# A change to a kernel

A Trainium2 kernel in raw Bass. Each change is traced through the code before it is run; then its result is given, and at the end why.

## The inputs

From the reference program:

~~~python
D_MODEL = 1024
BATCH = 1
SEQ = 256
DEPTH = 2
HEAD_DIM = 64
D_RNN = D_MODEL // 2
H_RNN = D_RNN // HEAD_DIM
RNN_BLOCK = D_RNN // H_RNN
CONV_W = 4
RG_C = 8.0
H_FOX = (D_MODEL // 2) // HEAD_DIM
FOX_W = H_FOX * HEAD_DIM
H_SB = D_MODEL // HEAD_DIM
SB_W = H_SB * HEAD_DIM
D_FF = 11 * D_MODEL // 4
Q_BLOCK = 128
RMS_EPS = 1e-6
N_EVEN = (DEPTH + 1) // 2
N_ODD = DEPTH // 2
HY_IN = 2 * D_RNN + 3 * FOX_W + H_FOX
HY_MIX = D_RNN + FOX_W
GRID_W = 64
CTX_LEN = 256
A_HEADS = 8
A_KV_HEADS = 2
A_WINDOW = 128
A_BLOCK = 128
B_HEADS = 8
NA_ROWS = 8
NA_COLS = 16
QA_W = A_HEADS * HEAD_DIM
KVA_W = A_KV_HEADS * HEAD_DIM
QKVB_W = B_HEADS * HEAD_DIM
EVEN_SPLITS = (QA_W, QA_W + KVA_W, QA_W + 2 * KVA_W, QA_W + 2 * KVA_W + QKVB_W, QA_W + 2 * KVA_W + 2 * QKVB_W)
EVEN_IN = QA_W + 2 * KVA_W + 3 * QKVB_W
EVEN_OUT = (A_HEADS + B_HEADS) * HEAD_DIM
C_HEADS = 16
C_Q_RANK = 384
C_KV_RANK = 256
C_NOPE = 64
C_ROPE = 32
C_V = 64
C_IN = C_Q_RANK + C_KV_RANK + C_ROPE
def setup_inputs(seed=0):
    out = dict(first_inputs(seed))
    for name, value in second_inputs(seed + 1).items():
        if name != "x":
            out[name + "_2"] = value
    return out
def setup_inputs(seed=0):
    import zlib
    import numpy as np
    out = dict(_drawn_inputs(seed))
    spreads = {}
    factors = {'rg_conv_b': 2.921,
     'rg_gate_b': 8.0,
     'fox_qk_norm': 4.707,
     'norm_mix_2': 8.0,
     'a_q_norm_2': 8.0,
     'a_k_norm_2': 8.0,
     'a_sink_2': 8.0,
     'b_q_norm_2': 8.0,
     'b_k_norm_2': 8.0,
     'b_rpb_2': 8.0,
     'o_qa_norm_2': 8.0,
     'o_kva_norm_2': 7.807,
     'o_qn_nope_2': 8.0,
     'o_qn_rope_2': 8.0,
     'o_kn_nope_2': 8.0,
     'o_kn_rope_2': 8.0}
    for name, (base, spread) in spreads.items():
        noise = np.random.default_rng([zlib.crc32(name.encode()), seed]).standard_normal(out[name].shape)
        drawn = base * np.exp(spread * noise) if base else spread * noise
        out[name] = jnp.asarray(drawn.astype(out[name].dtype))
    for name, factor in factors.items():
        out[name] = (out[name] * factor).astype(out[name].dtype)
    return out
~~~

## The kernel

This version passes the check below. Parts that the changes do not touch are left out, as marked.

~~~python
from contextlib import ExitStack
import numpy as np
import concourse.bass as bass
from concourse import mybir
ALU = mybir.AluOpType
ACT = mybir.ActivationFunctionType
F32 = mybir.dt.float32
F32R = mybir.dt.float32r
AX_X = mybir.AxisListType.X
P = 128
D = 1024
DC = D // P
T = 256
TJ = 2 * T
# ... lines 15 to 22 left out
SLOT = 16 * P
# ... lines 24 to 45 left out
def build(nc, ap):
    with ExitStack() as ctx:
        def sb(name, shape, dt=F32):
            return ctx.enter_context(nc.sbuf_tensor(name, shape, dt))
        def sem(name):
            return ctx.enter_context(nc.semaphore(name))
        x = sb("x_res", [P, DC, TJ])
        hh = sb("h_hi", [P, DC, TJ], F32R)
        hl = sb("h_lo", [P, DC, TJ], F32R)
        raw = [sb(f"raw{i}", [P, SLOT]) for i in range(2)]
        wh = [sb(f"w_hi{i}", [P, SLOT], F32R) for i in range(2)]
        wl = [sb(f"w_lo{i}", [P, SLOT], F32R) for i in range(2)]
        scr = sb("scratch", [P, 4096])
        small = sb("small", [P, 64])
        vecs = sb("vecs", [P, NV])
        base_c = sb("base_c", [P, 2 * P])
        mods = sb("mods", [P, 96, 2])
        gmod = sb("gmod", [P, 6, DC])
        cond_s = sb("cond_silu", [P, DC, 2])
        raw_a = sb("raw_ada", [P, SLOT])
        creg = sb("const_region", [P, 2720])
        ARENA = 4 * 16384
        at = int(nc.sbuf_usable_end) // 64 * 64 - ARENA - 64
# ... lines 69 to 74 stand in the diff
        class Carve:
            def __init__(self, tile):
                self.tile, self.n = tile, 0
            def __call__(self, *dims):
                w = 1
                for d in dims:
                    w *= d
                v = self.tile[:, self.n:self.n + w]
                self.n += w
                if len(dims) == 2:
                    v = v.rearrange("p (a b) -> p a b", a=dims[0])
                if len(dims) == 3:
                    v = v.rearrange("p (a b c) -> p a b c", a=dims[0], b=dims[1])
                return v
        cs = Carve(scr)
        s_buf, p_buf, pt_buf = cs(2, 512), cs(3, 512), cs(2, 512)
        row_t = cs(512)
# ... lines 92 to 112 left out
        e_qk, k_dup, a_v, b_v = ca(13, TJ), ca(2, TJ), ca(4, P), ca(4, 512)
# ... lines 114 to 122 left out
        m_q, m_k, m_v = cm(16, T), cm(16, TJ), cm(4, 1024)
        cd = Carve(creg)
        m_sel, m_bsel, cos_m, sin_m, rot_m = cd(16, 32), cd(16, MQ), cd(T), cd(T), cd(MR)
        NCM = cd.n
        cl5 = Carve(arena)
        lat_c, lat_kv = cl5(3, T), cl5(2, TJ)
        def vec(name, i=0, rows=P):
            return vecs[0:rows, VOFF[name] + i:VOFF[name] + i + 1]
        base_loaded = sem("base_loaded")
        phase_loaded = [sem(f"phase_loaded{i}") for i in range(4)]
        bias_loaded = sem("bias_loaded")
        raw_loaded = [sem("raw_loaded0"), sem("raw_loaded1")]
        ada_loaded = sem("ada_loaded")
        ada_done = sem("ada_done")
        ada_in = sem("ada_in")
        hi_ready = sem("hi_ready")
        lo_ready = sem("lo_ready")
        gemm_done = sem("gemm_done")
        bank_free = sem("bank_free")
# ... lines 142 to 147 stand in the diff
        to_pe = sem("to_pe")
        sq_ready, sq_used = sem("sq_ready"), sem("sq_used")
        small_done, small_free = sem("small_done"), sem("small_free")
        score_done, score_in = sem("score_done"), sem("score_in")
        exp_done, prob_ready = sem("exp_done"), sem("prob_ready")
        turn_done, turn_in = sem("turn_done"), sem("turn_in")
        pv_done, y_ready = sem("pv_done"), sem("y_ready")
        sb_z_done, sb_z_in, sb_e_done, sb_n_in = sem("sb_z_done"), sem("sb_z_in"), sem("sb_e_done"), sem("sb_n_in")
        sb_i_done, sb_i_in, sb_w_done, sb_o_done, sb_y = (sem("sb_i_done"), sem("sb_i_in"), sem("sb_w_done"),
                                                          sem("sb_o_done"), sem("sb_y"))
        krope_done = sem("krope_done")
        stored = sem("stored")
        def wait(eng, s, v):
            if isinstance(v, int) and v <= 0:
                return
            eng.wait_ge(s, v)
        def loop(eng, n, body, peel):
# ... lines 165 to 169 left out
        def pick(t, i, cols):
            if isinstance(i, int):
                return t[:, i, cols]
            return t[:, bass.ds(i, 1), cols].rearrange("p a b -> p (a b)")
        def flat(t, start, size):
            return t[:, start:start + size] if isinstance(start, int) else t[:, bass.ds(start, size)]
# ... lines 176 to 183 left out
        def fox_jobs():
            for h in range(8):
                r = slice(64 * (h % 2), 64 * (h % 2) + 64)
# ... lines 187 to 190 left out
        def even_jobs():
            for base in (0, T):
                for kind in "ab":
                    for h in range(8):
                        r = slice(64 * (h % 2), 64 * (h % 2) + 64)
                        c = h // 2
                        L = TJ if base == 0 else T
                        k0 = TJ - L
                        tiles = range(k0 // P, 4)
                        for t in range(2):
                            cols = slice(base + t * P, base + (t + 1) * P)
                            if kind == "a":
                                g = h // 4
                                yield dict(q=e_qk[r, c, cols], k=k_dup[r, g, k0:TJ], L=L, scale=HD ** -0.5,
# ... lines 205 to 207 left out
                            else:
                                yield dict(q=e_qk[r, 5 + c, cols], k=e_qk[r, 9 + c, k0:TJ], L=L, scale=HD ** -0.5,
# ... lines 210 to 212 left out
        def latent_jobs():
            for h in range(16):
                for t in range(2):
                    yield dict(q=m_q[0:MQ, h, t * P:(t + 1) * P], k=m_k[0:MQ, h, :], L=TJ, scale=MQ ** -0.5,
# ... lines 217 to 220 left out
        def _(sp):
# ... lines 222 to 225 left out
            for name, n, width in weight_plan():
                panels = ap["weights"][off:off + n * P * width].rearrange("(n p w) -> n p w", p=P, w=width)
                def load(j, s, base=p, panels=panels, width=width):
                    wait(sp, lo_ready, 2 * (base + j - 1))
                    src = panels[j] if isinstance(j, int) else panels[bass.ds(j, 1)].rearrange("n p w -> (n p) w")
                    sp.dma_start(raw[s][:, 0:width], src).then_inc(raw_loaded[s], 16)
                first = 2 if p == 0 else 0
                for j in range(first):
                    load(j, (p + j) % 2)
                pairs = (n - first) // 2
                def body(i, base=p, first=first, load=load):
                    for j in range(2):
                        load(2 * i + first + j, (base + j) % 2)
# ... lines 239 to 242 left out
            wait(sp, bank_free, FINAL_UNITS + 2)
# ... lines 244 to 246 left out
        def _(pool):
            def ada_load(k):
                wait(pool, ada_done, k)
                src = ap["ada"][k] if isinstance(k, int) else ap["ada"][bass.ds(k, 1)].rearrange("n p w -> (n p) w")
                pool.dma_start(raw_a[:], src).then_inc(ada_loaded, 16)
            def ada_loads(first, end):
                if first == 0:
                    ada_load(0)
                with pool.Fori(max(first, 1), end) as k:
                    ada_load(k)
            ada_loads(0, 12)
            pool.wait_ge(gemm_done, EV["hy_in"])
            pool.dma_start(arena[:, fc0:fc1], ap["fox_c"]).then_inc(phase_loaded[0], 16)
            ada_loads(12, 34)
            pool.wait_ge(gemm_done, EV["sb_in"])
# ... lines 262 to 264 left out
            pool.wait_ge(gemm_done, EV["e_in"])
# ... lines 266 to 270 left out
        def _(act):
            pos = Pos()
            def hi(s, turn, e, w):
                act.wait_ge(raw_loaded[s], 16 * turn)
                wait(act, gemm_done, e)
                for a in (slice(0, w // 2), slice(w // 2, w)):
                    nc.scalar.activation(wh[s][:, a], raw[s][:, a], ACT.Copy).then_inc(hi_ready, 1)
            def hi_next(rel, i, per_iter, e, w):
                base = pos.p + rel + 1
                if not isinstance(i, int) or base + per_iter * i <= LAST_PANEL:
                    hi(base % 2, base // 2 + i * (per_iter // 2) + 1, e, w)
            def stage(n, per_iter, ev, units, extra=None, peel=0, last=False, w=SLOT):
                def body(i, last_turn=False):
                    for j in range(per_iter):
                        at_end = last_turn and j == per_iter - 1
                        if not (at_end and last):
# ... lines 287 to 289 left out
                if last or w < SLOT:
# ... lines 291 to 297 left out
            def swiglu(i, j):
                act.wait_ge(gemm_done, pos.e + 2 * i + j + 1)
# ... lines 300 to 377 left out
            norm(TJ)
# ... lines 379 to 383 left out
            norm(TJ)
# ... lines 385 to 387 left out
            norm(TJ)
# ... lines 389 to 391 left out
            norm(TJ)
# ... lines 393 to 405 left out
            stage(4, 4, 1, 2, last=True)
        @block.vector
        def _(dve):
# ... lines 409 to 426 left out
            def lo(s, p, w):
                for n, a in enumerate((slice(0, w // 2), slice(w // 2, w))):
                    dve.wait_ge(hi_ready, 2 * p + n + 1)
                    V.tensor_tensor(wl[s][:, a], raw[s][:, a], wh[s][:, a].bitcast(F32),
                                    ALU.subtract).then_inc(lo_ready, 1)
            def stage(n, per_iter, ev, units, evac, peel=0, last=False, w=SLOT):
                def body(i, last_turn=False):
                    for j in range(per_iter):
                        at_end = last_turn and j == per_iter - 1
                        if not (at_end and last):
                            lo_next(j, i, per_iter, SLOT if at_end else w)
                        evac(i, j)
                if last or w < SLOT:
# ... lines 440 to 446 left out
            def freed(u):
                dve.wait_ge(bank_free, u + 3)
            def swiglu_evac():
                base = pos.n("fseq")
                tb, gb, ab = pos.n("tanh"), pos.n("g"), pos.n("ada", 11) - 11
                def evac(i, j):
                    u = pos.u + 2 * i + j
                    bank = (pos.u + j) % 2
                    dve.wait_ge(gemm_done, pos.e + 2 * i + j + 1)
                    dve.wait_ge(tanh_done, tb + 2 * i + j + 1)
                    fs = base + 4 * i + 2 * j
                    V.scalar_tensor_tensor(ffn_u[:], ffn_t[:, j, :], 1.0, psum[:, bank, 0:T], ALU.add,
                                           ALU.mult).then_inc(ffn_seq, 1)
                    dve.wait_ge(ffn_seq, fs + 1)
                    V.tensor_tensor(ffn_g[:], ffn_u[:], psum[:, bank, T:2 * T], ALU.mult).then_inc(bank_free, 1)
                    freed(u)
                    c = 2 * i + j
                    V.tensor_copy(flat(gh, c * T, T), ffn_g[:]).then_inc(ffn_seq, 1)
                    dve.wait_ge(ffn_seq, fs + 2)
                    V.tensor_tensor(flat(gl, c * T, T), ffn_g[:], flat(gh, c * T, T).bitcast(F32),
                                    ALU.subtract).then_inc(g_ready, 1)
                    dve.wait_ge(g_ready, gb + 2 * i + j + 1)
                    if j == 1:
                        ada_evac(ab + i)
                return evac
            def ada_evac(k):
                dve.wait_ge(ada_done, k + 1)
                m = mods[:, 2 * k:2 * k + 2, :] if isinstance(k, int) else mods[:, bass.ds(2 * k, 2), :]
                c0 = VOFF["ada_b"] + 2 * k
# ... lines 476 to 482 stand in the diff
                    u = pos.u + 2 * i + j // per_unit
# ... lines 484 to 491 stand in the diff
                u = pos.u + 2 * i + j
                dve.wait_ge(gemm_done, pos.e + 2 * i + j + 1)
                k = 2 * i + j
                xs = x[:, 2 * k:2 * k + 2, 0:T] if isinstance(k, int) else x[:, bass.ds(2 * k, 2), 0:T]
                V.tensor_tensor(xs, psum[:, (pos.u + j) % 2, :].rearrange("p (a b) -> p a b", a=2), xs,
                                ALU.add).then_inc(bank_free, 1)
                freed(u)
            def squares(parts):
                for src in parts:
                    q = pos.n("sq")
                    wait(dve, sq_used, q - 1)
                    V.tensor_tensor(sq_buf[0:src.shape[0], q % 2, 0:src.shape[1]], src, src,
                                    ALU.mult).then_inc(sq_ready, 1)
                    pos.n("sq", 1)
            def small_unit():
                u = pos.n("su", 1)
# ... lines 508 to 512 left out
            def root(rows, n, factor, eps=EPS):
                b = small_unit()
                free_small(V.tensor_scalar(row_t[0:rows, 0:n], psum[0:rows, b, 0:n], factor, eps, ALU.mult, ALU.add))
                ask(V.reciprocal(row_t[0:rows, 0:n], row_t[0:rows, 0:n]))
            def split(c, cols, t, shift=None):
# ... lines 518 to 521 left out
                else:
                    k = do(V.tensor_scalar(hh[:, c, cols], t, shift, None, ALU.add))
                    after(k)
                    V.scalar_tensor_tensor(hl[:, c, cols], t, shift, hh[:, c, cols].bitcast(F32), ALU.add,
                                           ALU.subtract).then_inc(h_ready, 1)
                pos.n("h", 1)
            def norm(parts, factor, halves):
                n = parts[0].shape[1]
                squares(parts)
                root(P, n, factor)
# ... lines 532 to 541 left out
            def plain_norm(name, i):
                norm([x[:, c, 0:T] for c in range(DC)], 1.0,
                     [(slice(0, T), lambda c: vec(name, DC * i + c), None, 0)])
# ... lines 545 to 552 left out
            def softmax_jobs(jobs):
                base = pos.n("jobs")
                for k in range(len(jobs) + 4):
                    if k < len(jobs):
# ... lines 557 to 561 left out
                        if job["fox"]:
                            h, t = job["fox"]
                            kk = do(V.scalar_tensor_tensor(sb_, f_mask[:, t, :], ci[:, t, h:h + 1], cj[:, h, :],
                                                           ALU.add, ALU.subtract))
                            dve.wait_ge(score_done, j + 1)
                            after(kk)
                            step(V.scalar_tensor_tensor(sb_, ps, job["scale"], sb_, ALU.mult, ALU.add))
                            src, sc = sb_, 1.0
                        elif job["bias"] is not None:
                            dve.wait_ge(score_done, j + 1)
                            do(V.scalar_tensor_tensor(sb_[:, 0:T], ps[:, 0:T], job["scale"], job["bias"],
                                                      ALU.mult, ALU.add))
# ... lines 574 to 583 left out
                    if 1 <= k <= len(jobs):
# ... lines 585 to 588 left out
                        if job["sink"] is not None:
                            step(V.tensor_tensor(tot, tot, small[:, 20 + bf:21 + bf], ALU.add))
# ... lines 591 to 604 left out
            def evac_copies(copies, e):
                dve.wait_ge(gemm_done, e)
                for n, (dst, src) in enumerate(copies):
                    ins = V.tensor_copy(dst, src)
                    if n == len(copies) - 1:
                        ins.then_inc(bank_free, 1)
                freed(pos.u)
                pos.u += 1
                pos.e += 1
            def proj(units, last=False):
                lo_next(0, 0, 1)
                pos.p += 1
                for unit in units:
                    evac_copies(unit(pos.u % 2), pos.e + 1)
            V.memset(small[:, 60:61], 0.0).then_inc(bank_free, 1)
            V.memset(small[:, 61:62], 0.0).then_inc(bank_free, 1)
            lo(0, 0, SLOT)
            dve.wait_ge(base_loaded, 48)
            cond = vecs[:, VOFF["cond"]:VOFF["cond"] + 16]
            ask(V.memset(small[:, 62:63], 0.0))
            step(V.scalar_tensor_tensor(small[:, 24:40], small[:, 24:40], 1.0, cond, ALU.add, ALU.mult))
            tell_pe(V.tensor_scalar(cond_s[:].rearrange("p a b -> p (a b)"), small[:, 24:40], 0.5, None, ALU.mult))
            def ffn(f, peel=0):
                stage(11, 2, 1, 2, swiglu_evac(), peel=peel)
# ... lines 629 to 635 stand in the diff
                        ada_evac(44 + i)
                stage(4, 4, 1, 2, evac, w=FH * P)
            def hybrid():
                halves = lambda b: psum[:, b, :].rearrange("p (a b) -> p a b", a=2)
                for k in range(2):
                    proj([lambda b, k=k: [(u_pad[:, 2 * k:2 * k + 2, 3:3 + T], halves(b))]])
                for k in range(2):
                    proj([lambda b, k=k: [(gate_t[:, 2 * k:2 * k + 2, :], halves(b))]])
                for k in range(4):
                    proj([lambda b, k=k: [(f_qk[:, 2 * k:2 * k + 2, :], halves(b))]])
                for k in range(2):
                    proj([lambda b, k=k: [(f_v[:, :, k * T:(k + 1) * T], halves(b))]])
                dve.wait_ge(phase_loaded[0], 16)
                lam = vecs[:, VOFF["lam"]:VOFF["lam"] + 4]
                u_, w_, q_, sp4 = small[:, 44:48], small[:, 48:52], small[:, 52:56], small[:, 56:60]
                step(V.tensor_scalar(q_, lam, -1.0, None, ALU.mult))
                ask(V.tensor_tensor(u_, q_, lam, ALU.min))
                step(V.tensor_scalar(w_, u_, 1.0, None, ALU.add))
                step(V.tensor_scalar(sp4, w_, -1.0, 1e-30, ALU.add, ALU.max))
# ... lines 655 to 658 left out
                step(V.tensor_tensor(w_, w_, q_, ALU.add))
# ... lines 660 to 664 left out
                for c in range(4):
                    last = do(V.tensor_scalar(xc[:, c, :], u_pad[:, c, 3:3 + T], cw(3, c), vec("conv_b", c),
                                              ALU.mult, ALU.add))
                for j in range(3):
                    for c in range(4):
                        after(pos.n("seq") - 3)
                        last = do(V.scalar_tensor_tensor(xc[:, c, :], u_pad[:, c, j:j + T], cw(j, c), xc[:, c, :],
                                                         ALU.mult, ALU.add))
                after(last)
                tell_pe(V.memset(small[:, 63:64], 0.0))
                for c in range(4):
                    b = small_unit()
                    free_small(V.tensor_scalar(ra[:, c, :], psum[:, b, 0:T], vec("gate_b", c), None, ALU.add))
                    b = small_unit()
                    free_small(V.tensor_scalar(ia[:, c, :], psum[:, b, 0:T], vec("gate_b", 4 + c), None, ALU.add))
                    ask(V.memset(small[:, 63:64], 0.0))
                    ask(V.memset(small[:, 63:64], 0.0))
                for c in range(4):
                    last = do(V.tensor_scalar(ra[:, c, :], ra[:, c, :], 1.0, sp4[:, c:c + 1], ALU.add, ALU.mult))
                after(last)
# ... lines 685 to 688 left out
                step(V.scalar_tensor_tensor(th[:, :, :], a2, 1.0, th[:, :, :], ALU.add, ALU.mult))
                ask(V.tensor_scalar(th[:, :, :], th[:, :, :], -1.0, 1e-34, ALU.mult, ALU.max))
                step(V.scalar_tensor_tensor(ia[:, :, :], ia[:, :, :], 1.0, xc[:, :, :], ALU.add, ALU.mult))
                step(V.scalar_tensor_tensor(ia[:, :, :], ia[:, :, :], 0.5, th[:, :, :], ALU.mult, ALU.mult))
                for c in range(4):
                    last = do(V.tensor_tensor_scan(th[:, c, :], ra[:, c, :], ia[:, c, :], 0.0, ALU.mult, ALU.add))
                step(V.tensor_tensor(xc[:, :, :], gate_t[:, :, :], gate_t[:, :, :], ALU.mult))
                step(V.tensor_scalar(xc[:, :, :], xc[:, :, :], 0.044715, 1.0, ALU.mult, ALU.add))
                ask(V.tensor_tensor(xc[:, :, :], xc[:, :, :], gate_t[:, :, :], ALU.mult))
                step(V.scalar_tensor_tensor(ra[:, :, :], ra[:, :, :], 1.0, gate_t[:, :, :], ALU.add, ALU.mult))
                step(V.scalar_tensor_tensor(ra[:, :, :], ra[:, :, :], 0.5, th[:, :, :], ALU.mult, ALU.mult))
                b = small_unit()
                free_small(V.tensor_scalar(lf[0:8, 0, :], psum[0:8, b, 0:T], vec("fox_fb", 0, 8), None, ALU.add))
# ... lines 702 to 705 left out
                tell_pe(V.tensor_tensor_scan(lf[0:8, 1, :], ones_r[0:8, :], lf[0:8, 0, :], 0.0, ALU.mult, ALU.add))
# ... lines 707 to 713 left out
                for c in range(4):
                    split(c, slice(0, T), ra[:, c, :])
# ... lines 716 to 719 left out
            def stick():
                base_q = s_qk
                def evac_qk(i, j):
                    u = pos.u + 2 * i + j
                    dve.wait_ge(gemm_done, pos.e + 2 * i + j + 1)
                    k = 2 * i + j
                    V.tensor_copy(base_q[:, bass.ds(2 * k, 2), :] if not isinstance(k, int) else base_q[:, 2 * k:2 * k + 2, :],
                                  psum[:, (pos.u + j) % 2, :].rearrange("p (a b) -> p a b", a=2)).then_inc(bank_free, 1)
                stage(4, 2, 1, 2, evac_qk)
                def evac_v(i, j):
                    dve.wait_ge(gemm_done, pos.e + 2 * i + j + 1)
                    k = 2 * i + j
                    V.tensor_copy(s_v[:, :, bass.ds(k * T, T)] if not isinstance(k, int) else s_v[:, :, k * T:(k + 1) * T],
                                  psum[:, (pos.u + j) % 2, :].rearrange("p (a b) -> p a b", a=2)).then_inc(bank_free, 1)
                stage(2, 2, 1, 2, evac_v)
                dve.wait_ge(phase_loaded[1], 16)
                for h in range(16 + 4):
                    if h < 16:
# ... lines 738 to 740 left out
                        step(V.scalar_tensor_tensor(z, psum[:, 2 + h % 2, 0:384], HD ** -0.5, s_mask[:],
                                                    ALU.mult, ALU.add))
                        V.scalar_tensor_tensor(sb_e[:, h % 2, :], z, -1.0, z, ALU.mult, ALU.max).then_inc(sb_z_in, 1)
                    if 1 <= h <= 16:
# ... lines 745 to 747 left out
                        V.scalar_tensor_tensor(sb_n[:, g % 2, :], sb_z[:, g % 4, :], 0.0, sb_e[:, g % 2, :], ALU.max,
                                               ALU.add).then_inc(sb_n_in, 1)
                    if 2 <= h <= 17:
                        g = h - 2
                        dve.wait_ge(sb_i_done, g + 1)
                        V.tensor_tensor(sb_z[:, g % 4, :], psum[:, 4 + g % 2, 0:384], sb_z[:, g % 4, :],
                                        ALU.add).then_inc(sb_i_in, 1)
# ... lines 755 to 763 left out
            def mod(layer, what, c, who):
                return mods[:, 48 * layer + 8 * what + c, who:who + 1]
            def derive(layer, which, name, who, slot):
                c0 = 48 * layer + 8 * (1 + 3 * which)
                g = vecs[:, VOFF[name] + 8 * layer:VOFF[name] + 8 * layer + 8]
                step(V.scalar_tensor_tensor(gmod[:, slot, :], mods[:, c0:c0 + 8, who], 1.0, g, ALU.add, ALU.mult))
            def mod_norm(layer, which, whos):
# ... lines 771 to 773 left out
                norm([x[:, c, 0:T * len(whos)] for c in range(DC)], 1.0,
                     [(slice(T * who, T * who + T), lambda c, who=who: gmod[:, who, c:c + 1],
                       lambda c, who=who: mod(layer, 3 * which, c, who), 0) for who in whos])
            def gated_unit(c, bank, e, u, layer, what, joint):
                dve.wait_ge(gemm_done, e)
                m = 48 * layer + 8 * what + c
                for who in range(2 if joint else 1):
                    cols = slice(T * who, T * who + T)
                    g = mods[:, m, who:who + 1] if isinstance(c, int) else \
                        mods[:, bass.ds(m, 1), who:who + 1].rearrange("p a b -> p (a b)")
                    xs = pick(x, c, cols)
                    ins = V.scalar_tensor_tensor(xs, psum[:, bank, cols], g, xs, ALU.mult, ALU.add)
                ins.then_inc(bank_free, 1)
                freed(u)
            def even():
# ... lines 789 to 799 left out
                head_norms([e_qk[:, c, :] for c in range(13)], 26, TJ, gains)
                tell_pe(V.memset(small[:, 63:64], 0.0))
                for c in range(5):
# ... lines 803 to 805 left out
                    step(V.tensor_tensor(e_qk[:, c, 0:T], e_qk[:, c, 0:T], tmp_buf[:, c % 4, :], ALU.add))
# ... lines 807 to 810 left out
                for h in range(8):
                    for t in range(2):
                        step(V.tensor_tensor(b_bias[:, t, h, :], b_bias[:, t, h, :], col_mask[:], ALU.add))
                tell_pe(V.memset(small[:, 63:64], 0.0))
                softmax_jobs(list(even_jobs()))
                def evac(i, j):
                    for m in range(2):
                        u = pos.u + 4 * i + 2 * j + m
                        gated_unit(4 * i + 2 * j + m, (pos.u + m) % 2, pos.e + 4 * i + 2 * j + m + 1, u, 0, 2, True)
                stage(2, 2, 2, 4, evac)
            def relu2(bank, e, u, dst, fs, gn):
                dve.wait_ge(gemm_done, e)
                V.tensor_scalar(mlp_r[:], psum[:, bank, :], 0.0, None, ALU.max).then_inc(bank_free, 1)
                freed(u)
                V.tensor_tensor(mlp_g[:], mlp_r[:], mlp_r[:], ALU.mult).then_inc(ffn_seq, 1)
                dve.wait_ge(ffn_seq, fs + 1)
                V.tensor_copy(flat(gh, dst, 512), mlp_g[:]).then_inc(ffn_seq, 1)
                dve.wait_ge(ffn_seq, fs + 2)
                V.tensor_tensor(flat(gl, dst, 512), mlp_g[:], flat(gh, dst, 512).bitcast(F32),
                                ALU.subtract).then_inc(g_ready, 1)
                dve.wait_ge(g_ready, gn)
            def mlp_joint():
# ... lines 833 to 835 left out
                        k = 4 * i + 2 * j + m
                        relu2((pos.u + m) % 2, pos.e + k + 1, pos.u + k, k * 512, fb + 2 * k, gb + k + 1)
                stage(4, 2, 2, 4, evac)
                pos.n("fseq", 32)
                pos.n("g", 16)
                def evac_out(i, j):
                    k = 2 * i + j
                    gated_unit(k, (pos.u + j) % 2, pos.e + k + 1, pos.u + k, 0, 5, True)
                stage(4, 2, 1, 2, evac_out)
            def mlp_latent():
                fb, gb = pos.n("fseq"), pos.n("g")
                def evac(i, j):
                    k = 2 * i + j
                    relu2((pos.u + j) % 2, pos.e + k + 1, pos.u + k, k * 512, fb + 2 * k, gb + k + 1)
                stage(8, 2, 1, 2, evac)
                pos.n("fseq", 32)
                pos.n("g", 16)
# ... lines 853 to 859 stand in the diff
                proj([lambda b: [(lat_c[:, 2, :], psum[:, b, 0:T])], lambda b: [(lat_kv[:, 0, :], psum[:, b, :])]])
                proj([lambda b: [(lat_kv[:, 1, :], psum[:, b, :])],
                      lambda b: [(m_k[64:96, 0, :], psum[96:128, b, :])]])
                norm([lat_c[:, c, :] for c in range(3)], D / 384,
                     [(slice(0, T), lambda c: vec("qa_norm", c), None, 0)])
                norm([lat_kv[:, c, :] for c in range(2)], D / 256,
                     [(slice(T * w, T * w + T), lambda c: vec("kva_norm", c), None, 3) for w in range(2)])
                h = 0
                for n in (3, 3, 2):
                    proj([lambda b, h=h, m=m: [(m_q[0:MQ, h + 2 * m:h + 2 * m + 2, :],
                                                psum[0:MQ, b, :].rearrange("p (a b) -> p a b", a=2))]
                          for m in range(n)])
                    h += 2 * n
                for k in range(2):
                    proj([lambda b, k=k, m=m: [(m_k[0:64, 8 * k + m, :], psum[0:64, b, :])] for m in range(8)] +
                         [lambda b, k=k, m=m: [(m_v[:, m, 512 * k:512 * k + 512], psum[:, b, :])] for m in range(4)])
                dve.wait_ge(phase_loaded[3], 16)
                head_norms([m_q[0:MQ, h, :] for h in range(16)], 32, T, [vec("qn", 0, MQ)] * 16)
                head_norms([m_k[0:MQ, 0, :]] + [m_k[0:HD, h, :] for h in range(1, 16)], 32, TJ,
                           [vec("kn", 0, MQ)] + [vec("kn", 0, HD)] * 15)
                tell_pe(V.memset(small[:, 63:64], 0.0))
                for part in range(9):
# ... lines 882 to 890 left out
                    step(V.tensor_tensor(v, v, t_, ALU.add))
# ... lines 892 to 896 left out
                def evac(i, j):
                    u = pos.u + 2 * i + j
                    dve.wait_ge(gemm_done, pos.e + 2 * i + j + 1)
                    k = 2 * i + j
                    for m in range(2):
                        c = 2 * k + m
                        col = 48 + 16 + c
                        g = mods[:, col, 0:1] if isinstance(c, int) else \
                            mods[:, bass.ds(col, 1), 0:1].rearrange("p a b -> p (a b)")
                        xs = pick(x, c, slice(0, T))
                        ins = V.scalar_tensor_tensor(xs, psum[:, (pos.u + j) % 2, T * m:T * m + T], g, xs,
                                                     ALU.mult, ALU.add)
                    ins.then_inc(bank_free, 1)
                    freed(u)
# ... lines 911 to 924 left out
            dve.wait_ge(bank_free, pos.u + 2)
# ... lines 926 to 936 left out
        def _(pe):
            pos = Pos()
            mm = nc.tensor.matmul
            def told(n=1):
                pe.wait_ge(to_pe, pos.n("to_pe", n))
            def product(out, pairs):
                for n, (sh, sl, mh, ml) in enumerate(pairs):
                    mm(out, sh, mh, start=n == 0, stop=False)
                    mm(out, sh, ml, start=False, stop=False)
                    ins = mm(out, sl, mh, start=False, stop=n == len(pairs) - 1)
# ... lines 947 to 951 left out
            def bank(u):
                pe.wait_ge(bank_free, u + 1)
# ... lines 954 to 961 left out
            def wtile(s, k, c, width):
                a = k * width + c * P
                return wh[s][:, a:a + P], wl[s][:, a:a + P]
            def two_chunks(out, s, n=T, done=True):
                for m in range(2):
                    ins = product(out[:, m * n:(m + 1) * n],
                                  [(*wtile(s, k, m, 2 * P), hh[:, k, 0:n], hl[:, k, 0:n]) for k in range(DC)])
                return ins
            def ffn(f, peel=0):
                ab = pos.n("ada", 11) - 11
                def into(i, j, s):
                    bank(pos.u + 2 * i + j)
                    two_chunks(psum[:, (pos.u + j) % 2, :], s).then_inc(gemm_done, 1)
                    if j == 1:
                        ada(ab + i)
                pe.wait_ge(h_ready, pos.n("h"))
                stage(11, 2, 1, 2, into, peel=peel)
                pe.wait_ge(g_ready, pos.n("g", 22))
                def out_of(i, j, s):
# ... lines 981 to 993 stand in the diff
                stage(4, 4, 1, 2, out_of)
                pe.wait_ge(ada_in, ab + 11 + (4 if f == 3 else 0))
            def ada(k):
                pe.wait_ge(ada_loaded, 16 * k + 16)
                wait(pe, ada_in, k)
                for m in range(2):
                    for c in range(DC):
                        a = c * 2 * P + m * P
                        ins = mm(psum[:, ADA_BANK, 2 * m:2 * m + 2], raw_a[:, a:a + P], cond_s[:, c, :],
                                 start=c == 0, stop=c == DC - 1)
                ins.then_inc(ada_done, 1)
            def sums(tables, n, rows, last_rows=None):
                u = pos.n("su", 1)
                wait(pe, small_free, u - 6)
                out = psum[0:rows, 2 + (u - 1) % 6, 0:n]
                for k, t in enumerate(tables):
                    q = pos.n("sq", 1)
                    pe.wait_ge(sq_ready, q)
                    ins = mm(out, t, sq_buf[0:t.shape[0], (q - 1) % 2, 0:n], start=k == 0, stop=k == len(tables) - 1)
# ... lines 1013 to 1022 left out
            def head_norms(parts, rows, n, sel, bsel):
                sums([sel(c) for c in range(len(parts))], n, rows)
                told()
                for c, (m, w) in enumerate(parts):
                    b = small_out()
                    mm(psum[0:m, b, 0:w], bsel(c, m), row_t[0:rows, 0:w], start=True, stop=True).then_inc(small_done, 1)
            def softmax_jobs(jobs):
                base = pos.n("jobs")
                for k in range(len(jobs) + 3):
                    if k < len(jobs):
                        j, job = base + k, jobs[k]
                        wait(pe, exp_done, j - 1)
                        mm(psum[:, 2 + j % 2, 0:job["L"]], job["q"], job["k"], start=True,
# ... lines 1036 to 1044 left out
                    if k >= 3:
# ... lines 1046 to 1051 left out
                        for b, v in enumerate(job["v"]):
                            ins = mm(out, v, pt_buf[:, j % 2, b * P:(b + 1) * P], start=b == 0,
# ... lines 1054 to 1057 left out
            def unit():
                bank(pos.u)
# ... lines 1060 to 1067 left out
            def chunk_unit(s, m, width, n, kc=DC, src=(hh, hl), k0=0, col=None):
                a0 = m * P if col is None else col
                out = unit()
                product(out[:, 0:n], [(wh[s][:, k * width + a0:k * width + a0 + P],
                                       wl[s][:, k * width + a0:k * width + a0 + P],
                                       hh[:, k0 + k, 0:n], hl[:, k0 + k, 0:n]) for k in range(kc)]).then_inc(gemm_done, 1)
            def token_tiles(s, tiles, col, cols, width):
                out = unit()
                for n, t in enumerate(tiles):
                    ins = product(out[:, n * cols:(n + 1) * cols],
                                  [(hh[:, k, t * P:(t + 1) * P], hl[:, k, t * P:(t + 1) * P],
                                    wh[s][:, k * width + col:k * width + col + cols],
                                    wl[s][:, k * width + col:k * width + col + cols]) for k in range(DC)])
                ins.then_inc(gemm_done, 1)
            def hybrid():
                pe.wait_ge(h_ready, pos.n("h"))
                for k in range(8):
                    s = take()
                    two_chunks(unit(), s).then_inc(gemm_done, 1)
# ... lines 1087 to 1089 left out
                for c in range(4):
                    for g in range(2):
                        b = small_out()
                        mm(psum[:, b, 0:T], gw[:, g, c, :], xc[:, c, :], start=True, stop=True).then_inc(small_done, 1)
                b = small_out()
                for k in range(DC):
                    for n, part in enumerate((hh, hl)):
                        ins = mm(psum[0:8, b, 0:T], wf[:, k, :], part[:, k, 0:T].bitcast(F32),
# ... lines 1098 to 1104 left out
                for h in range(4):
                    b = small_out()
                    for m in range(2):
                        ins = mm(psum[:, b, m * T:(m + 1) * T], f_eh[0:8, 2 * h + m, :], lf[0:8, 1, :], start=True,
# ... lines 1109 to 1116 left out
            def out_proj():
                def work(i, j, s):
                    bank(pos.u + 2 * i + j)
                    two_chunks(psum[:, (pos.u + j) % 2, :], s).then_inc(gemm_done, 1)
                stage(2, 2, 1, 2, work)
            def stick():
                pe.wait_ge(h_ready, pos.n("h"))
                def qk(i, j, s):
                    bank(pos.u + 2 * i + j)
                    two_chunks(psum[:, (pos.u + j) % 2, :], s).then_inc(gemm_done, 1)
                stage(4, 2, 1, 2, qk)
                def vv(i, j, s):
                    bank(pos.u + 2 * i + j)
                    out = psum[:, (pos.u + j) % 2, :]
                    for t in range(2):
                        ins = product(out[:, t * T:(t + 1) * T],
                                      [(hh[:, k, t * P:(t + 1) * P], hl[:, k, t * P:(t + 1) * P],
                                        wh[s][:, k * T:(k + 1) * T], wl[s][:, k * T:(k + 1) * T]) for k in range(DC)])
                    ins.then_inc(gemm_done, 1)
                stage(2, 2, 1, 2, vv)
                pe.wait_ge(bank_free, pos.u + 2)
                pe.wait_ge(phase_loaded[1], 16)
                for h in range(16 + 3):
                    if h < 16:
                        r, c = slice(64 * (h % 2), 64 * (h % 2) + 64), h // 2
                        wait(pe, sb_z_in, h - 1)
                        out = psum[:, 2 + h % 2, :]
                        mm(out[:, 0:T], s_qk[r, 8 + c, 0:P], s_qk[r, c, :], start=True, stop=True)
                        mm(out[:, T:T + P], s_qk[r, 8 + c, P:T], s_qk[r, c, P:T], start=True,
                           stop=True).then_inc(sb_z_done, 1)
                    if 1 <= h <= 16:
# ... lines 1148 to 1152 left out
                        mm(out[:, 0:P], s_tri[:], sb_n[:, b, 0:P], start=True, stop=True)
                        mm(out[:, P:T], s_tri[:], sb_n[:, b, P:T], start=True, stop=False)
                        mm(out[:, P:T], s_ones[:], sb_n[:, b, T:T + P], start=False, stop=True)
                        mm(out[:, T:T + P], s_tri[:], sb_n[:, b, T:T + P], start=True, stop=True).then_inc(sb_i_done, 1)
                    if h >= 3:
# ... lines 1158 to 1164 left out
                        mm(o[:, 0:P], s_v[:, 0, g * HD:(g + 1) * HD], sb_w[:, b, 0:P], start=True, stop=True)
                        mm(o[:, P:T], s_v[:, 0, g * HD:(g + 1) * HD], sb_w[:, b, P:T], start=True, stop=False)
                        mm(o[:, P:T], s_v[:, 1, g * HD:(g + 1) * HD], sb_w[:, b, T:T + P], start=False,
# ... lines 1168 to 1170 left out
            def joint_chunks(i, j, s, per_iter):
                for m in range(2):
                    bank(pos.u + 2 * per_iter * i + 2 * j + m)
                    product(psum[:, (pos.u + m) % 2, :],
                            [(*wtile(s, k, m, 2 * P), hh[:, k, :], hl[:, k, :]) for k in range(DC)]
                            ).then_inc(gemm_done, 1)
            def even():
                pe.wait_ge(h_ready, pos.n("h"))
                for k in range(9):
                    s = take()
                    if k == 2:
                        chunk_unit(s, 0, 2 * P, TJ)
                        token_tiles(s, range(4), P, P, 2 * P)
                    elif k < 7:
                        for m in range(2):
                            chunk_unit(s, m, 2 * P, TJ)
# ... lines 1187 to 1190 left out
                head_norms([(P, TJ)] * 13, 26, TJ, lambda c: e_sel[:, c, 0:26], lambda c, m: e_bsel[0:26, c, :])
                told()
                for c in range(5):
                    b = small_out()
                    mm(psum[:, b, 0:T], rot_a[:], e_qk[:, c, 0:T], start=True, stop=True).then_inc(small_done, 1)
# ... lines 1196 to 1198 left out
            def mlp_joint():
                stage(4, 2, 2, 4, lambda i, j, s: joint_chunks(i, j, s, 2))
                pe.wait_ge(g_ready, pos.n("g", 16))
                def out_of(i, j, s):
                    bank(pos.u + 2 * i + j)
                    product(psum[:, (pos.u + j) % 2, :],
                            [(wh[s][:, k * P:(k + 1) * P], wl[s][:, k * P:(k + 1) * P],
                              gh[:, k * TJ:(k + 1) * TJ], gl[:, k * TJ:(k + 1) * TJ]) for k in range(16)]
                            ).then_inc(gemm_done, 1)
                stage(4, 2, 1, 2, out_of)
            def mlp_latent():
                pe.wait_ge(h_ready, pos.n("h"))
                def into(i, j, s):
                    bank(pos.u + 2 * i + j)
                    two_chunks(psum[:, (pos.u + j) % 2, :], s).then_inc(gemm_done, 1)
                stage(8, 2, 1, 2, into)
                pe.wait_ge(g_ready, pos.n("g", 16))
                def out_of(i, j, s):
# ... lines 1217 to 1229 stand in the diff
                pe.wait_ge(h_ready, pos.n("h"))
                s = take()
                chunk_unit(s, 0, 2 * P, T)
                chunk_unit(s, 1, 2 * P, T)
                s = take()
                chunk_unit(s, 0, 2 * P, T)
                chunk_unit(s, 1, 2 * P, TJ)
                s = take()
                chunk_unit(s, 0, 160, TJ)
                chunk_unit(s, 0, 160, TJ, col=32)
                norm(T, 3)
                norm(TJ, 2, 2)
                pe.wait_ge(h_ready, pos.n("h"))
                for n in (3, 3, 2):
                    s, width = take(), 2 * n * MQ
                    for m in range(n):
                        out = unit()
                        for r in range(2):
                            a = (2 * m + r) * MQ
                            ins = product(out[0:MQ, r * T:(r + 1) * T],
                                          [(wh[s][:, k * width + a:k * width + a + MQ],
                                            wl[s][:, k * width + a:k * width + a + MQ],
                                            hh[:, k, 0:T], hl[:, k, 0:T]) for k in range(3)])
                        ins.then_inc(gemm_done, 1)
                for k in range(2):
                    s = take()
                    for m in range(8):
                        chunk_unit(s, m, D, TJ, kc=2, k0=3)
                    wv = [w[s][:].rearrange("p (k h d) -> p k h d", k=2, d=P) for w in (wh, wl)]
                    for t in range(4):
                        out = unit()
                        product(out[:, :], [(hh[:, 3 + kk, t * P:(t + 1) * P], hl[:, 3 + kk, t * P:(t + 1) * P],
                                             wv[0][:, kk, :, HD:P], wv[1][:, kk, :, HD:P]) for kk in range(2)]
                                ).then_inc(gemm_done, 1)
                pe.wait_ge(phase_loaded[3], 16)
                head_norms([(MQ, T)] * 16, 32, T, lambda c: m_sel[0:MQ, c, :], lambda c, m: m_bsel[0:32, c, 0:m])
                head_norms([(MQ, TJ)] + [(HD, TJ)] * 15, 32, TJ, lambda c: m_sel[0:HD if c else MQ, c, :],
                           lambda c, m: m_bsel[0:32, c, 0:m])
                told()
                for part in range(9):
                    b = small_out()
                    v = (m_q[64:96, 2 * part:2 * part + 2, :] if part < 8 else m_k[64:96, 0:1, 0:T])
                    mm(psum[64:96, b, 0:T * v.shape[1]], rot_m[64:96, :], v, start=True, stop=True).then_inc(small_done, 1)
# ... lines 1273 to 1290 left out
            norm(TJ, halves=2)
            even()
            norm(TJ, halves=2)
# ... lines 1294 to 1296 left out
            norm(TJ, halves=2)
# ... lines 1298 to 1317 left out
def _weights(i):
# ... lines 1319 to 1321 left out
        ins = []
# ... lines 1323 to 1354 left out
    flat, at = np.empty(total, np.float32), 0
    for name, n, w in weight_plan():
        assert len(parts[name]) == n, name
        for a in parts[name]:
            assert a.shape == (P, w), (name, a.shape)
            flat[at:at + P * w] = a.reshape(-1)
            at += P * w
# ... lines 1362 to 1415 left out
def _arrays(i):
# ... lines 1417 to 1422 left out
    out["x"] = np.ascontiguousarray(both.T.reshape(DC, P, TJ).transpose(1, 0, 2))
# ... lines 1424 to 1471 left out
~~~

## The check

Each version is built for the chip and then run in the instruction-level simulator with its race detector on. The run must end, and the outputs must be finite and agree with the reference within bounds. A version can fail by a data race, a semaphore race, a deadlock, NaN or inf, wrong values, a read of memory that it has not written, or a refusal by the build. The simulator fills memory that was never written with NaN and refuses most reads of bytes that still belong to an earlier tile.

## Change 1, to the kernel above

~~~diff
--- before.py
+++ after.py
@@ -69,6 +69,7 @@
         gh = nc.alloc_sbuf_tensor_at("g_hi", [P, 8192], F32R, offset=at)
         gl = nc.alloc_sbuf_tensor_at("g_lo", [P, 8192], F32R, offset=at + ARENA // 2)
         arena = nc.alloc_sbuf_tensor_at("arena", [P, 16384], F32, offset=at)
+        g_both = nc.alloc_sbuf_tensor_at("g_both", [P, 2, 8192], F32R, offset=at)
         assert int(nc.sbuf_base) <= at
         psum = ctx.enter_context(nc.psum_tensor("psum", [P, 8, 512], F32))
         ident, mean_w = base_c[:, 0:P], base_c[:, P:2 * P]
@@ -142,6 +143,7 @@
         tanh_done = sem("tanh_done")
         ffn_seq = sem("ffn_seq")
         g_ready = sem("g_ready")
+        cross_added = sem("cross_added")
         h_ready = sem("h_ready")
         seq = sem("seq")
         to_act, from_act = sem("to_act"), sem("from_act")
@@ -476,7 +478,10 @@
                 b = vecs[:, c0:c0 + 2] if isinstance(k, int) else vecs[:, bass.ds(c0, 2)]
                 V.tensor_tensor(m, psum[:, ADA_BANK, 0:4].rearrange("p (a b) -> p a b", a=2),
                                 b.unsqueeze(2).broadcast_to([P, 2, 2]), ALU.add).then_inc(ada_in, 1)
-            def residual_evac(factor, per_unit):
+            def wide_seq(ins, n):
+                ins.then_inc(cross_added, 1)
+                dve.wait_ge(cross_added, n + 1)
+            def residual_evac(factor, per_unit, f):
                 def evac(i, j):
                     if j % per_unit != per_unit - 1:
                         return
@@ -484,8 +489,9 @@
                     bank = (pos.u + j // per_unit) % 2
                     dve.wait_ge(gemm_done, pos.e + 2 * per_unit * i + j + 1)
                     c = 2 * i + j // per_unit
-                    V.scalar_tensor_tensor(pick(x, c, slice(0, T)), psum[:, bank, 0:T], factor,
-                                           pick(x, c, slice(0, T)), ALU.mult, ALU.add).then_inc(bank_free, 1)
+                    xs = pick(x, c, slice(0, T))
+                    wide_seq(V.scalar_tensor_tensor(xs, psum[:, bank, T:TJ], factor, xs, ALU.mult, ALU.add), 8 * f + c)
+                    V.scalar_tensor_tensor(xs, psum[:, bank, 0:T], factor, xs, ALU.mult, ALU.add).then_inc(bank_free, 1)
                     freed(u)
                 return evac
             def pair_evac(i, j):
@@ -629,7 +635,7 @@
                 pos.n("fseq", 44)
                 pos.n("tanh", 22)
                 pos.n("g", 22)
-                residual = residual_evac(0.25, 2)
+                residual = residual_evac(0.25, 2, f)
                 def evac(i, j):
                     residual(i, j)
                     if f == 3 and j == 3:
@@ -853,7 +859,15 @@
                 def evac_out(i, j):
                     if j % 2:
                         k = 2 * i + j // 2
-                        gated_unit(k, (pos.u + j // 2) % 2, pos.e + 4 * i + j + 1, pos.u + k, 1, 5, False)
+                        bank = (pos.u + j // 2) % 2
+                        dve.wait_ge(gemm_done, pos.e + 4 * i + j + 1)
+                        m = 48 + 8 * 5 + k
+                        g = mods[:, m, 0:1] if isinstance(k, int) else \
+                            mods[:, bass.ds(m, 1), 0:1].rearrange("p a b -> p (a b)")
+                        xs = pick(x, k, slice(0, T))
+                        wide_seq(V.scalar_tensor_tensor(xs, psum[:, bank, T:TJ], g, xs, ALU.mult, ALU.add), 8 * 4 + k)
+                        V.scalar_tensor_tensor(xs, psum[:, bank, 0:T], g, xs, ALU.mult, ALU.add).then_inc(bank_free, 1)
+                        freed(pos.u + k)
                 stage(4, 4, 1, 2, evac_out, last=True)
             def latent():
                 proj([lambda b, m=m: [(lat_c[:, m, :], psum[:, b, 0:T])] for m in range(2)])
@@ -981,13 +995,12 @@
                     half = j % 2
                     if half == 0:
                         bank(pos.u + 2 * i + j // 2)
-                    out = psum[:, (pos.u + j // 2) % 2, 0:T]
+                    out = psum[:, (pos.u + j // 2) % 2, :]
                     for k in range(FH):
                         a, g0 = k * P, (half * FH + k) * T
                         first, last = half == 0 and k == 0, half == 1 and k == FH - 1
-                        mm(out, wh[s][:, a:a + P], gh[:, g0:g0 + T], start=first, stop=False)
-                        mm(out, wh[s][:, a:a + P], gl[:, g0:g0 + T], start=False, stop=False)
-                        ins = mm(out, wl[s][:, a:a + P], gh[:, g0:g0 + T], start=False, stop=last)
+                        mm(out, wh[s][:, a:a + P], g_both[:, :, g0:g0 + T], start=first, stop=False)
+                        ins = mm(out[:, 0:T], wl[s][:, a:a + P], gh[:, g0:g0 + T], start=False, stop=last)
                     ins.then_inc(gemm_done, 1)
                     if f == 3 and j == 3:
                         ada(44 + i)
@@ -1217,13 +1230,12 @@
                     half = j % 2
                     if half == 0:
                         bank(pos.u + 2 * i + j // 2)
-                    out = psum[:, (pos.u + j // 2) % 2, 0:T]
+                    out = psum[:, (pos.u + j // 2) % 2, :]
                     for k in range(16):
                         a, g0 = k * P, (half * 16 + k) * T
                         first, last = half == 0 and k == 0, half == 1 and k == 15
-                        mm(out, wh[s][:, a:a + P], gh[:, g0:g0 + T], start=first, stop=False)
-                        mm(out, wh[s][:, a:a + P], gl[:, g0:g0 + T], start=False, stop=False)
-                        ins = mm(out, wl[s][:, a:a + P], gh[:, g0:g0 + T], start=False, stop=last)
+                        mm(out, wh[s][:, a:a + P], g_both[:, :, g0:g0 + T], start=first, stop=False)
+                        ins = mm(out[:, 0:T], wl[s][:, a:a + P], gh[:, g0:g0 + T], start=False, stop=last)
                     ins.then_inc(gemm_done, 1)
                 stage(4, 4, 1, 2, out_of)
             def latent():
~~~

### Trace

1. Hunks in order.
 - Buffers: adds `g_both`, `[P, 2, 8192]` F32R at `offset=at`.
 - Semaphores: adds `cross_added`.
 - DVE helper: adds `wide_seq(ins, n)`, which increments `cross_added` and waits for `n + 1`. `residual_evac` takes a new argument `f`.
 - Residual evacuation: two in-place adds into `x[:, c, 0:T]`, from columns T:TJ and then 0:T of bank 0 or 1.
 - `ffn`: passes `f`.
 - `mlp_latent` on DVE: `gated_unit` is inlined with the same two adds, counts 32 + k.
 - PE `out_of` in `ffn` and in `mlp_latent`: `out` is the full bank. One matmul has a 2 x 256 moving operand, and one `wl` matmul goes into `out[:, 0:T]`.

2. Does `g_both` name the right bytes? One row is 2 * 8192 * 4 = 65536 bytes, equal to ARENA. Plane 0 covers at..at+32767, exactly `gh`. Plane 1 starts at at+32768, which is `at + ARENA // 2`, exactly `gl`. `arena` already overlaps both through the same placement call, and no new bytes are taken.

3. Which slices are read, and who writes them?
 - In `ffn`, the writers put c*T for c = 2*i + j, with i up to 10, so 22 chunks cover columns 0..5631. `fseq` 44 and `g` 22 agree with that. The reader uses `(half * FH + k) * T`. The value of FH is in left-out lines, but the index is unchanged.
 - In `mlp_latent`, 16 writes of 512 columns fill 0..8191. The last read is (16+15)*256 = 7936..8191, inside the plane.

4. Can the wide matmul read `gl` before it is written? It now reads `gl` one instruction earlier than before. PE first executes `pe.wait_ge(g_ready, pos.n("g", 22))`, or 16 for the latent. `g_ready` is incremented by the subtract that writes `gl`, and that subtract waits for the `gh` copy through `ffn_seq`. Both planes are complete at that wait.

5. Is the operand legal? The moving AP is [P, 2, 256], with steps 8192 and 1 elements, under the 16-bit limit. It has 512 moving columns and writes 512 fp32, one 2 KiB bank. The partition comes from dim 0. A 3-D moving operand against a 2-D `out[:, :]` already exists in the latent value projection (`wv[0][:, kk, :, HD:P]`, 8 x 64). A 512-column F32R moving operand exists in `joint_chunks`. The dtype of `g_both` is F32R, and the writers produce through F32R views of the same bytes.

6. The written bits, with half 0, k = 0:
 - The wide matmul has start=True. It clears the bank's bits, overwrites all 512 columns and sets the bits.
 - Next, `mm(out[:, 0:T], wl..., start=False)` adds to 0:T only.
 - Later k and half 1 use start=False and add everywhere. No second start falls inside the bank before the end.
 - Result: 0:T = sum(wh*gh + wl*gh) and T:TJ = sum(wh*gl). Their sum is the same three products as before.

7. Columns T:TJ never see stop=True, because only the last `wl` matmul carries `stop=last`, on 0:T. Does that matter? The Trainium skill's PSUM page says that the last-matmul flag has no observable effect and that a synchronised read of a partial sum is allowed. A builder or simulator that tracked groups by exact column range could object, but no printed line shows one. The values are complete because matmuls finish in program order and `gemm_done` is on the final matmul.

8. Does widening to the full bank disturb another user? Banks 0 and 1 hold all the GEMM units, and `two_chunks` already fills all 512 columns of them. `sums` uses `2 + (u - 1) % 6`, so 2..7. ADA_BANK is in a left-out line. `into` already interleaves `ada` with full-bank units, and the `ada(44 + i)` in `out_of` comes after that unit's last matmul.

9. Bank reuse. PE waits for `bank_free` >= u + 1 before unit u. Two initial memsets give 2, so unit 2 needs unit 0 freed. In the new evacuation only the second add increments `bank_free`. Can the first add still be reading the bank then? DVE waits for the first add's completion through `cross_added` before issuing the second, so its reads are over. There is one `bank_free` increment per unit, as before, and `freed(u)` still waits for u + 3.

10. Read-after-write on `xs`. The second add reads what the first wrote. The DRAIN does not make this safe, so a wait is needed. `wide_seq` supplies it: the increment is on the add itself, followed by `dve.wait_ge(cross_added, n + 1)`. The final x write is covered by `bank_free` and `freed(u)`.

11. Counts of `cross_added`:
 - f = 0: i = 0, j = 1 gives c = 0, count 1, wait 1. j = 3 gives c = 1, wait 2. i = 2, j = 1 gives c = 4, wait 5. i = 3, j = 3 gives c = 7, wait 8.
 - f = 1 starts at wait 9, and f = 3 ends at 32.
 - `mlp_latent`: k = 0 waits for 33, k = 7 waits for 40.
 This needs the calls to run f = 0, 1, 2, 3 and then the latent once. The call lines are left out. The ada numbering (11 per ffn, so f = 3 starts at 33, and 44 + i follows under `f == 3`) fits f = 3 being the fourth. `layer` 1 in the latent fits a single call. Only DVE increments and waits, one at a time, so no wait can be met by a different increment.

12. Early returns: `residual_evac` returns unless j % 2 == 1, and the latent acts under `if j % 2`. Each gives 2 per i and 8 per stage, equal to the step of 8. Does the last trip lose a unit through `last=True`? The printed DVE stage pattern skips only `lo_next`; `evac(i, j)` still runs.

13. Loop registers: the waits use 8*f + 2*i + const, the same form as the `gemm_done` waits. `bass.ds(m, 1)` with m = 88 + k reaches 95 of 96 and matches `gated_unit` with layer 1, what 5. `mods[:, m, 0:1]` is the same operand as before. The `gemm_done` value is unchanged.

14. New DVE operands: each add has one PSUM tensor and one SBUF tensor, and output equals input in place, as before. The PSUM start is 1024 bytes into the bank, aligned. There is no pair of SBUF tensor inputs.

15. Arithmetic: (x + f*B) + f*A against x + f*(A + B) differs only by fp32 rounding, and B is a small correction. The bounds should absorb it.

16. Weighing. No race, shortage or wrong product emerged. The riskiest access is the second `xs` add after the first; `dve.wait_ge(cross_added, n + 1)` closes it. What stays open is the missing stop on T:TJ and the unseen order of the f calls. The forecast is a pass.

Verdict before the run: it passes the check (chance of passing: 86 in 100).

### Result

The version read memory that it had not written, or went out of bounds.

~~~text
RuntimeError: Attempt to read data for sbuf tensor g_both_52 (id: 27) accessed memory that's potentially conflicting with
  - g_hi_49 (line 69, 
~~~

## Trying a fix

The message refuses a read through `g_both_52` (id 27) as potentially conflicting with `g_hi_49`, allocated at line 69; it is cut there. `flat(gh, c * T, T)` and `flat(gl, c * T, T)` write through `g_hi` and `g_lo`. The change then makes PE read `g_both[:, :, g0:g0 + T]`, a third allocation at `offset=at`. The addresses agree, but the bytes still belong to the names that wrote them; `arena` coexists likely because it reads what it wrote itself. The repair must give writers and readers one owner. Defining `gh` and `gl` as planes 0 and 1 of `g_both` does this for `swiglu_evac`, `relu2`, both changed `out_of` functions and the joint `out_of` at once. Changing only the wide reads would leave the mismatch or lose the wide matmul.

~~~diff
--- before.py
+++ after.py
@@ -67,8 +67,7 @@
         ARENA = 4 * 16384
         at = int(nc.sbuf_usable_end) // 64 * 64 - ARENA - 64
-        gh = nc.alloc_sbuf_tensor_at("g_hi", [P, 8192], F32R, offset=at)
-        gl = nc.alloc_sbuf_tensor_at("g_lo", [P, 8192], F32R, offset=at + ARENA // 2)
+        g_both = nc.alloc_sbuf_tensor_at("g_both", [P, 2, 8192], F32R, offset=at)
+        gh, gl = g_both[:, 0, :], g_both[:, 1, :]
         arena = nc.alloc_sbuf_tensor_at("arena", [P, 16384], F32, offset=at)
-        g_both = nc.alloc_sbuf_tensor_at("g_both", [P, 2, 8192], F32R, offset=at)
         assert int(nc.sbuf_base) <= at
         psum = ctx.enter_context(nc.psum_tensor("psum", [P, 8, 512], F32))
~~~

Every printed write and read of the two planes now goes through `g_both`, at the same addresses and with the same counts, so the refusal should go. Views already accept `bass.ds` and `bitcast` elsewhere. The remaining risks are a left-out use that needs a tensor handle, and a check that spans the gap between planes, where columns 5632..8191 may still belong to `arena` after a mixer. Neither is shown, so a pass is likelier than not. Chance of passing: 80 in 100.

The patched version passed the check.

The run confirms that one owner for both planes satisfies the check, with the wide matmuls and the two-part adds kept; the patched version was not run on a chip. Addresses, counts and order stay as they were, so the patch only quiets the check. It gives up none of the change, and the printed code shows no other place to mend.

## Why change 1 failed

The rule comes from the message and from the stated check: the simulator ties SBUF bytes to the named tensor that wrote them, and refuses most reads under another name. Before the change each matmul of the two changed `out_of` functions took its moving operand as `gh` or `gl`, the name its writer had used. The patched version still has `arena` over the same bytes and passes, so an overlap of allocations alone is not what the check refuses.

On a chip an operand is a start address with steps and counts, as the Trainium skill's SBUF page says, and `pe.wait_ge(g_ready, ...)` orders the writes before the reads. Only the checker objects, though no chip run shows it (not run).

The trace in hindsight. Step 2 went wrong. It showed that `g_both` covers the bytes of `gh` and `gl`, then excused the new name with "`arena` already overlaps both through the same placement call". That overlap is of another kind: in the printed lines of the kernel before the change, data written as `gh` and `gl` is read as `gh` and `gl`, and `arena[:, fc0:fc1]` is filled by a DMA under its own name. Sharing an address across phases was taken as proof that data may be passed between names.

Steps 4 and 5 are true as far as they go but left the same gap: "Both planes are complete at that wait" and "the same bytes" settle time and address, but not ownership. Step 16 then went wrong in its weighing: it named the second `xs` add as the riskiest access and listed only the missing stop and the order of the f calls as open. A search for writers under the new name finds none in the printed code of the failing version.

The open point in step 7, no stop on T:TJ, did no harm in the simulator: the patched version keeps those matmuls and passes. It also keeps the `cross_added` counts of step 11.

To carry over. When a change adds a second allocation over bytes that another named tensor fills, look for a write under the new name before its first read; matching addresses and correct semaphores do not satisfy this simulator for most reads, while views of the one allocation that last wrote the bytes do.
